# S5 rotate-back stage: splitting the real and imaginary state into product terms that TensorE sums in PSUM, with the Vector, GpSimd and TensorE loops and scratch layout adjusted

A Trainium2 kernel in raw Bass, reviewed for correctness before it was run.

## The reference

~~~python
import math
import jax, jax.numpy as jnp
from jax import lax
import numpy as np
D_MODEL = 1024
BATCH = 1
SEQ = 256
DEPTH = 1
N_META = 16
S5_GROUP = 16
S5_GROUPS = 32
S5_WIDTH = S5_GROUP * S5_GROUPS
S5_STATE = 64
DT_MIN = 0.001
DT_MAX = 0.1
HG_HEADS = 4
HG_HEAD_DIM = 128
HG_WIDTH = HG_HEADS * HG_HEAD_DIM
CHUNK = 64
N_BRANCH = 2
IN_WIDTH = S5_WIDTH + 4 * HG_WIDTH + N_BRANCH * D_MODEL
IN_SPLITS = (S5_WIDTH, S5_WIDTH + HG_WIDTH, S5_WIDTH + 2 * HG_WIDTH,
             S5_WIDTH + 3 * HG_WIDTH, S5_WIDTH + 4 * HG_WIDTH)
N_EXPERTS = 32
TOP_K = 4
D_EXPERT = D_MODEL
SWIGLU_ALPHA = 1.702
SWIGLU_LIMIT = 7.0
MOE_BLOCK = 256
EPS = 1e-6
kernel_name = "hybrid_s5_hgrn2_moe_meta"
def rmsnorm(x, gain):
    x32 = x.astype(jnp.float32)
    y = x32 * lax.rsqrt(jnp.mean(x32 * x32, axis=-1, keepdims=True) + EPS)
    return (y * gain.astype(jnp.float32)).astype(x.dtype)
def s5_mixer(u, lam_re, lam_im, log_dt, b_re, b_im, c_re, c_im, d_skip, w_glu):
    f32 = jnp.float32
    bsz, seq_len, _ = u.shape
    u32 = u.astype(f32).reshape(bsz, seq_len, S5_GROUPS, S5_GROUP)
    lam = lax.complex(lam_re.astype(f32), lam_im.astype(f32))
    dt = jnp.exp(log_dt.astype(f32))[:, None]
    lam_bar = jnp.exp(lam * dt)
    b_mat = lax.complex(b_re.astype(f32), b_im.astype(f32))
    b_bar = ((lam_bar - 1.0) / lam)[:, :, None] * b_mat
    bu = jnp.einsum('gph,blgh->blgp', b_bar, u32.astype(jnp.complex64))
    a = jnp.broadcast_to(lam_bar, bu.shape)
    def combine(left, right):
        a_l, b_l = left
        a_r, b_r = right
        return a_r * a_l, a_r * b_l + b_r
    _, states = lax.associative_scan(combine, (a, bu), axis=1)
    c_mat = lax.complex(c_re.astype(f32), c_im.astype(f32))
    y = jnp.real(jnp.einsum('ghp,blgp->blgh', c_mat, states)) + d_skip.astype(f32) * u32
    y = jax.nn.gelu(y.reshape(bsz, seq_len, S5_WIDTH))
    return y * jax.nn.sigmoid(y @ w_glu.astype(f32))
def hgrn2_mixer(q, fpre, v, g, lb, gn_gain):
    f32 = jnp.float32
    bsz, seq_len, _ = q.shape
    f = lb + (1.0 - lb) * jax.nn.sigmoid(fpre.astype(f32))
    logf = jnp.log(f)
    k = 1.0 - f
    q = jax.nn.silu(q.astype(f32))
    v = v.astype(f32)
    pad = CHUNK - N_META
    def to_chunks(t):
        t = jnp.pad(t, ((0, 0), (pad, 0), (0, 0)))
        n_chunks = t.shape[1] // CHUNK
        t = t.reshape(bsz, n_chunks, CHUNK, HG_HEADS, HG_HEAD_DIM)
        return t.transpose(1, 0, 3, 2, 4)
    qc, kc, vc, lc = to_chunks(q), to_chunks(k), to_chunks(v), to_chunks(logf)
    bc = jnp.cumsum(lc, axis=3)
    causal = jnp.tril(jnp.ones((CHUNK, CHUNK), dtype=bool))[:, :, None]
    def step(state, inp):
        qi, ki, vi, bi = inp
        diff = bi[:, :, :, None, :] - bi[:, :, None, :, :]
        decay = jnp.exp(jnp.where(causal, diff, -jnp.inf))
        scores = jnp.einsum('bhid,bhjd,bhijd->bhij', qi, ki, decay)
        o = scores @ vi + jnp.einsum('bhid,bhde->bhie', qi * jnp.exp(bi), state)
        b_last = bi[:, :, -1:, :]
        state = (jnp.exp(b_last[:, :, 0, :, None]) * state
                 + jnp.einsum('bhjd,bhje->bhde', ki * jnp.exp(b_last - bi), vi))
        return state, o
    s0 = jnp.zeros((bsz, HG_HEADS, HG_HEAD_DIM, HG_HEAD_DIM), f32)
    _, o = lax.scan(step, s0, (qc, kc, vc, bc))
    o = o.transpose(1, 0, 3, 2, 4).reshape(bsz, -1, HG_HEADS, HG_HEAD_DIM)[:, pad:]
    o = o * lax.rsqrt(jnp.mean(o * o, axis=-1, keepdims=True) + EPS)
    o = o.reshape(bsz, seq_len, HG_WIDTH) * gn_gain.astype(f32)
    return o * jax.nn.silu(g.astype(f32))
def moe(xn, w_router, b_router, w_gate_up, b_gate_up, w_down, b_down):
    f32 = jnp.float32
    bsz, seq_len, d = xn.shape
    tokens = xn.reshape(-1, d)
    n_tok = tokens.shape[0]
    logits = (tokens @ w_router + b_router).astype(f32)
    top_logits, top_idx = lax.top_k(logits, TOP_K)
    top_w = jax.nn.softmax(top_logits, axis=-1)
    n_assign = n_tok * TOP_K
    flat_e = top_idx.reshape(-1).astype(jnp.int32)
    flat_tok = jnp.repeat(jnp.arange(n_tok, dtype=jnp.int32), TOP_K)
    flat_w = top_w.reshape(-1)
    order = jnp.argsort(flat_e)
    sorted_e = flat_e[order]
    counts = jnp.bincount(flat_e, length=N_EXPERTS).astype(jnp.int32)
    padded = (counts + MOE_BLOCK - 1) // MOE_BLOCK * MOE_BLOCK
    padded_end = jnp.cumsum(padded)
    padded_start = padded_end - padded
    start = jnp.cumsum(counts) - counts
    rank = jnp.arange(n_assign, dtype=jnp.int32) - start[sorted_e]
    dest = padded_start[sorted_e] + rank
    n_blocks = -(-n_assign // MOE_BLOCK) + N_EXPERTS
    n_rows = n_blocks * MOE_BLOCK
    row_tok = jnp.full((n_rows,), n_tok, dtype=jnp.int32).at[dest].set(flat_tok[order])
    row_w = jnp.zeros((n_rows,), f32).at[dest].set(flat_w[order])
    block_start = jnp.arange(n_blocks, dtype=jnp.int32) * MOE_BLOCK
    block_e = jnp.minimum(jnp.searchsorted(padded_end, block_start, side='right'), N_EXPERTS - 1)
    tokens_pad = jnp.concatenate([tokens, jnp.zeros((1, d), tokens.dtype)], axis=0)
    x_rows = tokens_pad[row_tok].reshape(n_blocks, MOE_BLOCK, d)
    def expert_block(args):
        xb, e = args
        gu = xb @ w_gate_up[e] + b_gate_up[e]
        gate = jnp.minimum(gu[:, ::2], SWIGLU_LIMIT)
        up = jnp.clip(gu[:, 1::2], -SWIGLU_LIMIT, SWIGLU_LIMIT)
        glu = gate * jax.nn.sigmoid(gate * SWIGLU_ALPHA)
        return ((up + 1.0) * glu) @ w_down[e] + b_down[e]
    y_rows = lax.map(expert_block, (x_rows, block_e)).reshape(n_rows, d)
    y = jax.ops.segment_sum(y_rows * row_w[:, None].astype(y_rows.dtype), row_tok,
                            num_segments=n_tok + 1)[:n_tok]
    return y.reshape(bsz, seq_len, d).astype(xn.dtype)
def setup_inputs(seed: int = 0) -> dict:
    key = jax.random.key(seed)
    ks = jax.random.split(key, 32)
    f32 = jnp.float32
    nrm = lambda k, shape, scale: jax.random.normal(k, shape, f32) * scale
    L_ = DEPTH
    x = jax.random.normal(ks[0], (BATCH, SEQ, D_MODEL), f32)
    meta_tokens = nrm(ks[1], (N_META, D_MODEL), 1.0)
    norm1_gain = 1.0 + nrm(ks[2], (L_, D_MODEL), 0.02)
    w_in = nrm(ks[3], (L_, D_MODEL, IN_WIDTH), D_MODEL ** -0.5)
    s5_lambda_re = -0.5 * jnp.exp(nrm(ks[4], (L_, S5_GROUPS, S5_STATE), 0.01))
    s5_lambda_im = (jnp.pi * jnp.arange(S5_STATE, dtype=f32))[None, None, :] + nrm(ks[5], (L_, S5_GROUPS, S5_STATE), 0.01)
    s5_log_dt = jax.random.uniform(ks[6], (L_, S5_GROUPS), f32, math.log(DT_MIN), math.log(DT_MAX))
    s5_b_re = nrm(ks[7], (L_, S5_GROUPS, S5_STATE, S5_GROUP), (2 * S5_GROUP) ** -0.5)
    s5_b_im = nrm(ks[8], (L_, S5_GROUPS, S5_STATE, S5_GROUP), (2 * S5_GROUP) ** -0.5)
    s5_c_re = nrm(ks[9], (L_, S5_GROUPS, S5_GROUP, S5_STATE), (2 * S5_STATE) ** -0.5)
    s5_c_im = nrm(ks[10], (L_, S5_GROUPS, S5_GROUP, S5_STATE), (2 * S5_STATE) ** -0.5)
    s5_d = nrm(ks[11], (L_, S5_GROUPS, S5_GROUP), 1.0)
    s5_w_glu = nrm(ks[12], (L_, S5_WIDTH, S5_WIDTH), S5_WIDTH ** -0.5)
    hgrn_lb_logits = nrm(ks[13], (L_ + 1, HG_WIDTH), 0.1)
    hgrn_norm_gain = 1.0 + nrm(ks[14], (L_, HG_WIDTH), 0.02)
    w_branch_s5 = nrm(ks[15], (L_, S5_WIDTH, D_MODEL), S5_WIDTH ** -0.5)
    w_branch_hgrn = nrm(ks[16], (L_, HG_WIDTH, D_MODEL), HG_WIDTH ** -0.5)
    w_out = nrm(ks[17], (L_, D_MODEL, D_MODEL), D_MODEL ** -0.5)
    norm2_gain = 1.0 + nrm(ks[18], (L_, D_MODEL), 0.02)
    w_router = nrm(ks[19], (L_, D_MODEL, N_EXPERTS), D_MODEL ** -0.5)
    b_router = nrm(ks[20], (L_, N_EXPERTS), 0.01)
    w_gate_up = nrm(ks[21], (L_, N_EXPERTS, D_MODEL, 2 * D_EXPERT), D_MODEL ** -0.5)
    b_gate_up = nrm(ks[22], (L_, N_EXPERTS, 2 * D_EXPERT), 0.01)
    w_down = nrm(ks[23], (L_, N_EXPERTS, D_EXPERT, D_MODEL), D_EXPERT ** -0.5)
    b_down = nrm(ks[24], (L_, N_EXPERTS, D_MODEL), 0.01)
    final_norm_gain = 1.0 + nrm(ks[25], (D_MODEL,), 0.02)
    return {"x": x, "meta_tokens": meta_tokens, "norm1_gain": norm1_gain, "w_in": w_in,
            "s5_lambda_re": s5_lambda_re, "s5_lambda_im": s5_lambda_im, "s5_log_dt": s5_log_dt,
            "s5_b_re": s5_b_re, "s5_b_im": s5_b_im, "s5_c_re": s5_c_re, "s5_c_im": s5_c_im,
            "s5_d": s5_d, "s5_w_glu": s5_w_glu, "hgrn_lb_logits": hgrn_lb_logits,
            "hgrn_norm_gain": hgrn_norm_gain, "w_branch_s5": w_branch_s5, "w_branch_hgrn": w_branch_hgrn,
            "w_out": w_out, "norm2_gain": norm2_gain, "w_router": w_router, "b_router": b_router,
            "w_gate_up": w_gate_up, "b_gate_up": b_gate_up, "w_down": w_down, "b_down": b_down,
            "final_norm_gain": final_norm_gain}
def reference(x, meta_tokens, norm1_gain, w_in, s5_lambda_re, s5_lambda_im, s5_log_dt,
              s5_b_re, s5_b_im, s5_c_re, s5_c_im, s5_d, s5_w_glu, hgrn_lb_logits,
              hgrn_norm_gain, w_branch_s5, w_branch_hgrn, w_out, norm2_gain, w_router, b_router,
              w_gate_up, b_gate_up, w_down, b_down, final_norm_gain):
    f32 = jnp.float32
    bsz = x.shape[0]
    meta = jnp.broadcast_to(meta_tokens[None].astype(x.dtype), (bsz, N_META, D_MODEL))
    h = jnp.concatenate([meta, x], axis=1)
    lower_bounds = jnp.cumsum(jax.nn.softmax(hgrn_lb_logits.astype(f32), axis=0), axis=0)
    for l in range(DEPTH):
        xn = rmsnorm(h, norm1_gain[l])
        proj = xn @ w_in[l]
        u, q, fpre, v, og, gates = jnp.split(proj, IN_SPLITS, axis=-1)
        y_s5 = s5_mixer(u, s5_lambda_re[l], s5_lambda_im[l], s5_log_dt[l], s5_b_re[l], s5_b_im[l],
                        s5_c_re[l], s5_c_im[l], s5_d[l], s5_w_glu[l])
        y_hg = hgrn2_mixer(q, fpre, v, og, lower_bounds[l], hgrn_norm_gain[l])
        gate_s5, gate_hg = jnp.split(jax.nn.sigmoid(gates.astype(f32)), N_BRANCH, axis=-1)
        merged = (gate_s5 * (y_s5 @ w_branch_s5[l].astype(f32))
                  + gate_hg * (y_hg @ w_branch_hgrn[l].astype(f32)))
        h = h + merged.astype(h.dtype) @ w_out[l]
        h = h + moe(rmsnorm(h, norm2_gain[l]), w_router[l], b_router[l], w_gate_up[l],
                    b_gate_up[l], w_down[l], b_down[l])
    y = rmsnorm(h, final_norm_gain)[:, N_META:]
    return y
_drawn_inputs = setup_inputs
def setup_inputs(seed=0):
    import zlib
    import numpy as np
    out = dict(_drawn_inputs(seed))
    spreads = {}
    factors = {'s5_lambda_re': 200.0,
     'hgrn_lb_logits': 3.065,
     'hgrn_norm_gain': 2.841,
     'b_gate_up': 8.0,
     'b_down': 8.0,
     'final_norm_gain': 21.922,
     's5_lambda_im': 27.776,
     's5_log_dt': 31.496,
     's5_b_re': 34.928,
     's5_b_im': 52.752,
     's5_c_re': 27.056,
     's5_c_im': 25.032}
    for name, (base, spread) in spreads.items():
        noise = np.random.default_rng([zlib.crc32(name.encode()), seed]).standard_normal(out[name].shape)
        drawn = base * np.exp(spread * noise) if base else spread * noise
        out[name] = __import__('jax').numpy.asarray(drawn.astype(out[name].dtype))
    for name, factor in factors.items():
        out[name] = (out[name] * factor).astype(out[name].dtype)
    return out
~~~

## The kernel before

This version passed the check below.

Parts that the change does not touch are left out, as marked.

~~~python
from contextlib import ExitStack
import numpy as np
import concourse.bass as bass
from concourse import mybir
F32 = mybir.dt.float32
I32 = mybir.dt.int32
U32 = mybir.dt.uint32
ALU = mybir.AluOpType
ACT = mybir.ActivationFunctionType
AX = mybir.AxisListType.X
P = 128
META, SEQ = 16, 256
TOK = META + SEQ
D = 1024
KD = D // P
W5 = 512
KW = W5 // P
HEADS = 4
STATES = 32 * 64
ST = STATES // P
TT = SEQ // P
E = 32
TOPK = 4
LATE = 5
SLOTS = 64
EXTRA = 16
ITEMS = E + EXTRA
PIECES = 12
DOWN = PIECES - KD
PC = 2048
EPS = 1e-6
LIMIT = 7.0
LEVELS = [64, 32, 16, 8, 4, 2, 1]
MAGIC = 1.5 * 2.0 ** 23
TWO_PI = 6.2831850
GELU_C = 2 * 0.7978845608028654
C_ID, C_TRI, C_MASK = 0, P, 2 * P
C_T = C_MASK + len(LEVELS) * 64
C_IE = C_T + TOK
C_IS = C_IE + E
C_GC = C_IS + SLOTS
C_GB = C_GC + 2
C_PI = C_GB + 2
C_SEL = C_PI + 1
C_ALL = C_SEL + META
def shape_constants():
# ... lines 47 to 50 left out
    for n, m in enumerate(LEVELS):
# ... lines 52 to 54 left out
        c[:, C_MASK + 64 * n:C_MASK + 64 * (n + 1)] = same & left
    c[:, C_T:C_T + TOK] = np.arange(TOK)
    c[:, C_IE:C_IE + E] = np.arange(E)
    c[:, C_IS:C_IS + SLOTS] = np.arange(SLOTS)
# ... lines 59 to 64 left out
def build(nc, a, out):
    with ExitStack() as ctx:
        def sb(name, shape, dt=F32):
            return ctx.enter_context(nc.sbuf_tensor(name, shape, dt))
        def sem(name):
            return ctx.enter_context(nc.semaphore(name))
# ... lines 71 to 95 left out
        tri = cst[:, C_TRI:C_TRI + P]
        steps = cst[:, C_T:C_T + TOK]
        iota_e = cst[:, C_IE:C_IE + E]
        iota_s = cst[:, C_IS:C_IS + SLOTS]
        L0 = PIECES * PC
        xnT = at(ringf, L0, KD, TOK)
        uT = at(ringf, L0 + 2176, KW, TOK)
        v_a = at(ringf, L0 + 3264, TT, W5)
        v_m = ringf[0:META, L0 + 4288:L0 + 4288 + W5]
        ogT = at(ringf, L0 + 4800, KW, SEQ)
        blk = at(ringf, L0 + 5824, 4, 4, P)
        win = [at(ringf, s * 4096, KD, 512) for s in range(2)]
        qT = at(ringf, 4 * PC, KW, SEQ)
        kT = at(ringf, 4 * PC + 1024, KW, TOK)
        bT = at(ringf, 4 * PC + 2112, KW, TOK)
        xmn = ringf[0:META, 4 * PC:4 * PC + D]
        xm = ringf[0:META, 4 * PC + 1024:4 * PC + 1024 + D]
        s5r = at(ringf[0:ST], 4 * PC + 2112, 8, P)
        s5q = at(ringf[0:ST], 4 * PC + 3136, 3, P)
        B0 = 6 * PC
        NT = TOK
        turns = at(ringf, B0, NT)
        rnd = at(ringf, B0 + NT, NT)
        absf = at(ringf, B0 + 2 * NT, NT)
        frac = [at(ringf, B0 + (3 + i) * NT, NT) for i in range(2)]
        sinT = [at(ringf, B0 + (5 + i) * NT, NT) for i in range(2)]
        cosT = [at(ringf, B0 + (7 + i) * NT, NT) for i in range(2)]
        rot = [at(ringf, B0 + (9 + i) * NT, NT) for i in range(4)]
        zre = at(ringf, B0 + 13 * NT, NT)
        zim = at(ringf, B0 + 14 * NT, NT)
        xre = [at(ringf, B0 + (15 + i) * NT, NT) for i in range(2)]
        xim = [at(ringf, B0 + (17 + i) * NT, NT) for i in range(2)]
        H0 = B0 + 19 * NT
        bre = at(ringf, H0, ST, 16)
        bim = at(ringf, H0 + 256, ST, 16)
        bb = [at(ringf, H0 + 512 + 256 * i, ST, 16) for i in range(4)]
        bz = at(ringf, H0 + 1536, 2, 4, P)
        cn = at(ringf, H0 + 2560, 2, 4, 64)
        cz = at(ringf, H0 + 3072, 2, 4, P)
        xs = at(ringf, H0 + 4096, D)
        xs2 = at(ringf, H0 + 5120, D)
        v_parts = xs[:, 0:W5]
        pool_rot = [at(ringf, H0 + 6144 + i * NT, NT) for i in range(2)]
        M0 = B0
        y5 = at(ringf, M0, KW, SEQ)
        yt = at(ringf, M0 + 1024, KW, SEQ)
        g5 = at(ringf, M0 + 2048, KW, SEQ)
        fT = at(ringf, M0 + 3072, KW, TOK)
        sg = at(ringf, M0 + 4160, KW, SEQ)
        bc = at(ringf, M0 + 5184, 1024)
        kc = at(ringf, M0 + 6208, 1024)
        dec = at(ringf, M0 + 7232, 1024)
        qk = at(ringf, M0 + 8256, 1024)
        stot = at(ringf, M0 + 9280, 8, P)
        tmpl = at(ringf, M0 + 10304, 8, 64)
        qe = at(ringf, M0 + 3072, 1024)
        dgs = at(ringf, M0 + 1024, 1024)
        kh = at(ringf, M0 + 10816, KW, 144)
        eb = at(ringf, M0 + 1024, 1024)
        khT = at(ringf, M0 + 4160, KW, P)
        khTm = ringf[0:META, M0 + 4672:M0 + 4672 + W5]
        st0 = at(ringf, M0 + 5184, KW, P)
        st1 = at(ringf, M0 + 5696, KW, P)
        o2 = at(ringf, M0 + 7232, 1024)
        yh = at(ringf, M0 + 8256, KW, SEQ)
        orn = at(ringf, M0 + 6208, 1024)
        w_out = at(ringf, 0, KD, D)
# ... lines 163 to 185 left out
        ps = [ctx.enter_context(nc.psum_tensor(f"ps{i}", [P, 512], F32)) for i in range(8)]
# ... lines 187 to 191 left out
        cnt, cx, first = (rout[0:E, 348 + j:349 + j] for j in range(3))
        neg = rout[0:E, 352:352 + P]
        oh = rout[0:E, 480:480 + ITEMS + 2]
        ohc = rout[0:E, 530:530 + EXTRA]
        j3 = rout[0:E, 578:626]
        half = rout[0:1, 626:628]
        slT = rout[0:E, 640:640 + SEQ]
        wtT = rout[0:E, 896:896 + SEQ]
        islot = at(rout, 1152, TT, ITEMS + 2)
        iwt = at(rout, 1256, TT, ITEMS + 2)
        slot, wt = ([table[:, t, 0:E] for t in range(TT)] for table in (islot, iwt))
        s = {}
        for n in """consts xload0 xload1 meta rows s5rows bload cload glu_w branch5_w branchh_w out_w expert_rows
                    router_w router_b lastgain win0 win1 out_stored
                    ones_set xs_ready turned_x xnT_ready turned_m
                    rows_turned s5rows_turned s5cols_ready s5r_exp s5r_ang s5r_sin s5r_v
                    bz_ready b_turned b_laid c_turned c_laid
                    proj proj_free bu bu_free ph rounded sines scanned xs5 ysum
                    gelu_in gelu_sig g5_ready glu_mm glu_sig f_sig q_sig og_sig f_ready logf
                    kq_ready decay_in decay_out level_in level_mm level_used diag_mm
                    eb_in eb_out kh_in kh_exp kh_ready kh_turned khT_ready st_mm st1_ready stot_ready
                    qe_ready o_mm o2_ready ms_mm yh_ready y5_ready gate_sig br_mm mrg_ready wo_mm
                    x2_ready logit_mm logits_in exped mask_ready
                    rank_mm slot_ready tr_mm cnt_ready start_mm oh_ready item_mm idx_ready
                    rms_out ohb_used mixed sum_turned sumT_ready wrt_ready inv_ready count_ready og_used xim5 pool_turned parts_mm parts_ready diag_ready inv_mm
                    pick_ready gathered xg_ready gate_in gate_sg h_done
                    ct_mm ct_ready ysl_ready comb0 comb1 added0 added1 piece_used w_last
                    acol dch ach w_gate w_up pad_zero ohb_ready h_turned hT_ready w_pickw var_in root_out""".split():
            s[n] = sem(n)
        landed = [sem(f"landed{i}") for i in range(PIECES)]
        x_d = a["x"].rearrange("b (t p) d -> p (b t) d", p=P)
        win_d = a["w_in"].rearrange("l (k p) n -> p (l k) n", p=P)
        gu_d = a["w_gate_up"].rearrange("l e (k p) n -> p (l e k) n", p=P)
        dn_d = a["w_down"].rearrange("l e (k p) n -> p (l e k) n", p=P)
        GROUPS = [0, 2, 1, 3, 4, 5, 6, 7, 8]
        NG = len(GROUPS)
        V_GROUP = 3
        SUM_PARTS = (NG, 0)
        PROJ = [(n, m) for n in range(NG) for m in range(3 if GROUPS[n] == V_GROUP else 4)]
        PROJ.insert(PROJ.index((V_GROUP + 1, 1)), SUM_PARTS)
        def up_piece(q, e, i):
            q.dma_start(ring[:, i:i + 1, :], gu_d[:, bass.ds(e * KD + i, 1), :]).then_inc(landed[i], 16)
        def down_piece(q, e, j, place):
            q.dma_start(ring[:, bass.ds(place * DOWN + (KD + j), 1), :].rearrange("p a (c n) -> p (a c) n", c=2),
                        dn_d[:, bass.ds(e * KD + 2 * j, 2), :]).then_inc(landed[KD + j], 16)
        block = ctx.enter_context(nc.Block())
        @block.sync
        def _(sp):
            for t in range(TT):
# ... lines 241 to 265 left out
            down_piece(sp, 0, 3, 1)
            sp.wait_ge(s["og_used"], 1)
            down_piece(sp, 0, 2, 1)
            sp.wait_ge(landed[KD + 3], 16)
# ... lines 270 to 299 left out
                for j in range(DOWN):
                    if j == 0:
                        sp.wait_ge(s["piece_used"], (v + 1) * PIECES)
                    else:
                        sp.wait_ge(landed[KD + j], (v + 2) * 16)
                    down_piece(sp, e, j, (v + 1) % 2)
            with sp.Fori(0, n_early) as v:
                load_up(v, expert_of(v + 1), v + 2)
                load_down(v, expert_of(v + 2))
            load_up(n_early, expert_of(n_early + 1), n_early + 2)
            with sp.Fori(0, LATE) as q:
                v = sp.snap(n_early + q)
                load_up(v + 1, expert_of(v + 2), v + 2)
                load_down(v, expert_of(v + 2))
            for t in range(TT):
                sp.wait_ge(s["w_last"], t + 1)
                sp.dma_start(out.rearrange("b (t p) d -> p (b t) d", p=P)[:, t, :], x2[:, t, :]).then_inc(s["out_stored"], 16)
            sp.wait_ge(s["out_stored"], 16 * TT)
        @block.gpsimd
        def _(pool):
            nc.gpsimd.memset(ones[:, :], 1.0).then_inc(s["ones_set"], 1)
            z = slice(META, TOK)
            for i in range(ST):
                pool.wait_ge(s["scanned"], i + 1)
                if i >= 1:
                    pool.wait_ge(s["xim5"], i)
                if i >= 2:
                    pool.wait_ge(s["ysum"], i - 1)
                nc.gpsimd.tensor_tensor(out=pool_rot[0][:, z], in0=zre[:, z], in1=sinT[i % 2][:, z], op=ALU.mult)
                nc.gpsimd.tensor_tensor(out=pool_rot[1][:, z], in0=zim[:, z], in1=cosT[i % 2][:, z], op=ALU.mult)\
                    .then_inc(s["pool_turned"], 1)
                pool.wait_ge(s["pool_turned"], i + 1)
                nc.gpsimd.tensor_tensor(out=xim[i % 2][:, z], in0=pool_rot[0][:, z], in1=pool_rot[1][:, z], op=ALU.add)\
                    .then_inc(s["xim5"], 1)
            pool.wait_ge(s["mrg_ready"], 4)
            for q in range(1, 4):
                nc.gpsimd.memset(ohb[32 * q:32 * q + 32, :], 0.0)
                nc.gpsimd.memset(bgu[32 * q:32 * q + 32, :], 0.0)
                last = nc.gpsimd.memset(bdn[32 * q:32 * q + 32, :], 0.0)
            last.then_inc(s["pad_zero"], 1)
        @block.scalar
        def _(act):
            n_ach = [0]
            def link(ins):
                n_ach[0] += 1
                ins.then_inc(s["ach"], 1)
                act.wait_ge(s["ach"], n_ach[0])
            def f(o, i, fn, **k):
                return nc.scalar.activation(o, i, fn, **k)
            act.dma_start(cst[:, :], a["shape_consts"]).then_inc(s["consts"], 16)
            act.dma_start(s5r[:, 0, :], a["s5_lambda_re"].rearrange("l (i g) p -> (l i) (g p)", g=2)).then_inc(s["s5rows"], 16)
            act.dma_start(s5r[:, 1, :], a["s5_lambda_im"].rearrange("l (i g) p -> (l i) (g p)", g=2)).then_inc(s["s5rows"], 16)
            act.dma_start(small[0:ST, 0:2], a["s5_log_dt"].rearrange("l (i g) -> (l i) g", g=2)).then_inc(s["s5rows"], 16)
            act.dma_start(bre, a["s5_b_re"].rearrange("l (i g) p h -> (g p) (l i) h", g=2)).then_inc(s["bload"], 16)
            act.dma_start(bim, a["s5_b_im"].rearrange("l (i g) p h -> (g p) (l i) h", g=2)).then_inc(s["bload"], 16)
            act.dma_start(cn[:, 0], a["s5_c_re"].rearrange("l (t g) h p -> (g h) (l t) p", t=4)).then_inc(s["cload"], 16)
            act.dma_start(cn[:, 1], a["s5_c_im"].rearrange("l (t g) h p -> (g h) (l t) p", t=4)).then_inc(s["cload"], 16)
# ... lines 357 to 373 left out
            def sines_of(i):
                act.wait_ge(s["rounded"], i + 1)
                if i >= 2:
                    act.wait_ge(s["xs5"], i - 1)
                    act.wait_ge(s["xim5"], i - 1)
                f(sinT[i % 2], frac[i % 2], ACT.Sin, scale=-TWO_PI)
                if i >= 1:
                    act.wait_ge(s["sines"], i)
                link(f(absf, frac[i % 2], ACT.Abs))
                f(cosT[i % 2], absf, ACT.Sin, scale=-TWO_PI, bias=zero_c[:, 1:2]).then_inc(s["sines"], 1)
            n_proj = [0]
            def proj_copy(dst, rows=P):
# ... lines 386 to 447 left out
            act.wait_ge(s["ms_mm"], 1)
            f(rms[:, 0:8], ps[7][:, 0:8], ACT.Sqrt, scale=1.0 / P, bias=zero_c[:, 2:3]).then_inc(s["rms_out"], 1)
            gate_sigmoids(2)
            gate_sigmoids(3)
            for t in range(TT):
                for b in range(2):
                    act.wait_ge(s["sum_turned"], 2 * t + b + 1)
                    f(sumT[:, 4 * b:4 * b + 4, t * P:(t + 1) * P], ps[4 + 2 * t + b][:, :].rearrange("p (a n) -> p a n", a=4),
                      ACT.Copy).then_inc(s["sumT_ready"], 1)
                root(4 + t, small[:, 32 + t:33 + t])
                act.wait_ge(s["inv_ready"], t + 1)
                f(x2[:, t, :], x[:, t, :], ACT.Identity, scale=small[:, 34 + t:35 + t]).then_inc(s["x2_ready"], 1)
            act.wait_ge(s["logits_in"], TT)
            for t in range(TT):
                f(ex[t], lg[t], ACT.Exp, bias=nmx[t]).then_inc(s["exped"], 1)
            act.wait_ge(s["count_ready"], 1)
            n_items = act.value_load(idx[0:1, ITEMS:ITEMS + 1], min_val=E, max_val=ITEMS)
            def combine_parts(w):
# ... lines 466 to 477 left out
        def _(pe):
            def mm(o, l, r, start, stop):
                return nc.tensor.matmul(o, l, r, start=start, stop=stop, skip_group_check=True)
            def tr(o, i, n=P):
                return nc.tensor.transpose(o, i, ident[0:n, 0:n])
            def keep_warm(n, bank=5):
                for _ in range(n):
                    mm(ps[bank][:, 0:P], ones[:, :], ones[:, :], True, True)
            pe.wait_ge(s["ones_set"], 1)
            keep_warm(30, 7)
# ... lines 488 to 500 left out
            def proj_tile(n, m):
                q = n_proj[0]
                n_proj[0] += 1
                if (n, m) == SUM_PARTS:
                    pe.wait_ge(s["proj_free"], PROJ.index((V_GROUP, 2)) + 1)
                    mm(ps[q % 2][0:META, :], cst[:, C_SEL:C_SEL + META], v_parts, True, True).then_inc(s["proj"], 1)
                    return
                g = GROUPS[n]
# ... lines 509 to 512 left out
                for k in range(KD):
                    if g == V_GROUP and m == 2:
                        last = mm(ps[q % 2][32 * (k % 4):32 * (k % 4 + 1), :], xnT[:, k, 0:32], win[n % 2][:, k, :],
                                  k < 4, k >= 4)
                    elif g == V_GROUP:
                        lo, hi = ((META, META + P), (META + P, TOK))[m]
                        last = mm(ps[q % 2][0:hi - lo, :], xnT[:, k, lo:hi], win[n % 2][:, k, :], k == 0, k == KD - 1)
                    else:
                        lo = 0 if g in (0, 2) else META
                        last = mm(ps[q % 2][:, 0:TOK - lo], win[n % 2][:, k, m * P:(m + 1) * P], xnT[:, k, lo:TOK],
                                  k == 0, k == KD - 1)
                last.then_inc(s["proj"], 1)
            def bu(i):
                if i >= 2:
                    pe.wait_ge(s["bu_free"], i - 1)
                r = 32 * (i % 4)
                for c in range(2):
                    last = mm(ps[2 + 2 * (i % 2) + c][:, 0:TOK], blk[r:r + 32, c, i // 4, :], uT[r:r + 32, i // 4, :], True, True)
                last.then_inc(s["bu"], 1)
            def y_of(i):
                pe.wait_ge(s["xs5"], i + 1)
                pe.wait_ge(s["xim5"], i + 1)
                r, t = 32 * (i % 4), i // 4
                o = ps[6 + t // 2][r:r + 32, (t % 2) * SEQ:(t % 2 + 1) * SEQ]
                mm(o, blk[:, 2, t, r:r + 32], xre[i % 2][:, META:TOK], True, False)
                mm(o, blk[:, 3, t, r:r + 32], xim[i % 2][:, META:TOK], False, True).then_inc(s["ysum"], 1)
            keep_warm(5, 7)
            pe.wait_ge(s["xnT_ready"], 1)
            for m in range(3):
                proj_tile(0, m)
            pe.wait_ge(s["s5r_v"], 2)
            for j, row in enumerate((4, 5, 2, 3)):
                last = tr(ps[7][:, j * ST:(j + 1) * ST], s5r[:, row, :], ST)
            last.then_inc(s["s5rows_turned"], 1)
            proj_tile(0, 3)
            pe.wait_ge(s["bz_ready"], 1)
            for c in range(2):
                for t in range(4):
                    last = tr(ps[2 + c][:, t * P:(t + 1) * P], bz[:, c, t, :])
            last.then_inc(s["b_turned"], 1)
            for c in range(2):
                for t in range(4):
                    last = tr(ps[4 + c][:, t * P:(t + 1) * P], cz[:, c, t, :])
            last.then_inc(s["c_turned"], 1)
            tiles = PROJ[4:]
            pe.wait_ge(s["b_laid"], 1)
            pe.wait_ge(s["proj_free"], 4)
            bu(0)
            pe.wait_ge(s["c_laid"], 1)
            bu(1)
# ... lines 563 to 611 left out
            for h in range(HEADS):
                for c in range(TT):
                    j = 2 * h + c
                    o = ps[4 + j // 4][:, (j % 4) * P:(j % 4 + 1) * P]
                    mm(o, (st0, st1)[c][:, h, :], qe[:, j * P:(j + 1) * P], j % 4 == 0, False)
                    last = mm(o, v_a[:, c, h * P:(h + 1) * P], stot[:, j, :], False, j % 4 == 3)
            last.then_inc(s["o_mm"], 1)
            def branch(br, b):
# ... lines 620 to 635 left out
            branch(0, 1)
            pe.wait_ge(s["diag_ready"], 1)
            for b in range(2):
                last = mm(ps[6 + b][:, :], ones[:, :], dgs[:, 512 * b:512 * b + 512], True, True)
            last.then_inc(s["inv_mm"], 1)
            branch(0, 2)
            branch(0, 3)
# ... lines 643 to 653 left out
            def turn_sum(t, b):
                pe.wait_ge(s["mixed"], 2 * t + b + 1)
                for k in range(4):
                    last = tr(ps[4 + 2 * t + b][:, k * P:(k + 1) * P], x[:, t, (4 * b + k) * P:(4 * b + k + 1) * P])
                last.then_inc(s["sum_turned"], 1)
            def logit_parts(t):
                pe.wait_ge(s["sumT_ready"], 2 * t + 2)
                o = [ps[t][E * q:E * (q + 1), 0:P] for q in range(4)]
                for k in range(KD):
                    last = mm(o[k % 4], wrt[:, k, :], sumT[:, k, t * P:(t + 1) * P], k < 4, k >= 4)
                last.then_inc(s["parts_mm"], 1)
            def turn_logits(t):
                pe.wait_ge(s["parts_ready"], t + 1)
                tr(ps[4 + 2 * t][:, 0:P], lgq[:, t, :]).then_inc(s["logit_mm"], 1)
            pe.wait_ge(s["out_w"], 16)
# ... lines 669 to 674 left out
            turn_sum(1, 0)
            pe.wait_ge(s["wrt_ready"], 1)
            logit_parts(0)
            turn_sum(1, 1)
# ... lines 679 to 682 left out
            pe.wait_ge(s["mask_ready"], 1)
            mm(ps[0][:, 0:E], tri, mask[0], True, True)
            mm(ps[1][:, 0:E], tri, mask[1], True, False)
            mm(ps[1][:, 0:E], ones[:, :], mask[0], False, True)
            for t in range(TT):
                last = mm(ps[2][0:E, 0:1], mask[t], ones[:, 0:1], t == 0, t == TT - 1)
# ... lines 689 to 695 left out
            pe.wait_ge(s["cnt_ready"], 1)
            mm(ps[2][0:E, 1:2], tri[0:E, 0:E], cx, True, True)
            mm(ps[2][0:1, 2:3], ones[0:E, 0:1], cx, True, True).then_inc(s["start_mm"], 1)
            def gather(w):
                pe.wait_ge(s["pick_ready"], w + 1)
# ... lines 701 to 724 left out
            for t in range(TT):
# ... lines 726 to 728 left out
                mm(o[:, 64:64 + EXTRA], wtT[:, t * P:(t + 1) * P], further, True, True)
            mm(ps[7][0:1, 0:EXTRA], cst[0:E, C_PI:C_PI + 1], further, True, True).then_inc(s["item_mm"], 1)
            pe.wait_ge(s["expert_rows"], 32)
            turn_last(1)
            pe.wait_ge(s["count_ready"], 1)
            n_items = pe.value_load(idx[0:1, ITEMS:ITEMS + 1], min_val=E, max_val=ITEMS)
            n_pairs = pe.value_load(idx[0:1, ITEMS + 2:ITEMS + 3], min_val=E // 2, max_val=ITEMS // 2)
            def item(w, odd):
# ... lines 737 to 755 left out
                for h in range(2):
                    last = mm(ps[2][SLOTS * h:SLOTS * (h + 1), :], ohb, bdn[:, 512 * h:512 * h + 512], True, False)
                last.then_inc(s["ohb_used"], 1)
                pe.wait_ge(s["hT_ready"], w + 1)
                for k in range(KD):
# ... lines 761 to 763 left out
                    for h in range(2):
                        last = mm(ps[2][SLOTS * h:SLOTS * (h + 1), :], hT[:, k % 4, k // 4, :],
                                  wv[:, 512 * h:512 * h + 512],
                                  False, k == KD - 1)
                    if k % 2 == 1:
                        last.then_inc(s["piece_used"], 1)
# ... lines 770 to 776 left out
        def _(dve):
            n_dch = [0]
            V = nc.vector
# ... lines 780 to 785 left out
            def ts(o, i, s1, s2, op0, op1=None):
                return V.tensor_scalar(o, i, s1, s2, op0, op1) if op1 is not None else V.tensor_scalar(o, i, s1, None, op0)
            def stt(o, i0, sc, i1, op0, op1):
                return V.scalar_tensor_tensor(out=o, in0=i0, scalar=sc, in1=i1, op0=op0, op1=op1)
            def wide(col, n):
                return col.unsqueeze(2).to_broadcast([col.shape[0], col.shape[1], n])
            MU, AD, SU = ALU.mult, ALU.add, ALU.subtract
# ... lines 793 to 820 left out
            R = lambda j: s5r[:, j, :]
# ... lines 822 to 826 left out
            link(ts(R(6), R(3), float(1 / (2 * np.pi)), MAGIC, MU, AD))
            link(ts(R(6), R(6), MAGIC, None, SU))
            c1 = 6.28125
            c2 = float(np.float32(2 * np.pi - c1) // 2 ** -19 * 2 ** -19)
            c3 = float(2 * np.pi - c1 - c2)
            for c in (c1, c2, c3):
                link(stt(R(3), R(6), -c, R(3), MU, AD))
            link(ts(R(5), R(3), float(1 / (2 * np.pi)), 0.5, MU, ALU.min))
            ts(R(5), R(5), -0.5, None, ALU.max).then_inc(s["s5r_ang"], 1)
# ... lines 836 to 838 left out
            link(tt(R(7), R(7), R(4), MU))
            link(stt(R(7), R(7), -2.0, R(4), MU, AD))
            link(ts(R(7), R(7), -1.0, None, AD))
            link(tt(R(6), R(6), R(4), MU))
# ... lines 843 to 852 left out
            link(tt(q3, R(7), R(1), MU))
            link(tt(q2, q2, q3, SU))
            tt(R(3), q2, q1, MU).then_inc(s["s5r_v"], 1)
            dve.wait_ge(s["s5rows_turned"], 1)
# ... lines 857 to 864 left out
            link(tt(bb[3], bim, cr, MU))
            tt(bb[0], bb[0], bb[1], SU)
            link(tt(bb[2], bb[2], bb[3], AD))
            for c in range(2):
# ... lines 869 to 876 left out
            def fraction(i):
# ... lines 878 to 880 left out
                link(ts(rnd, turns, MAGIC, None, AD))
                stt(frac[i % 2], rnd, MAGIC, turns, SU, SU).then_inc(s["rounded"], 1)
            fraction(0)
            dve.wait_ge(s["b_turned"], 1)
            for c in range(2):
                last = V.tensor_copy(blk[:, c, :, :], ps[2 + c][:, :].rearrange("p (a n) -> p a n", a=4))
            last.then_inc(s["b_laid"], 1)
            dve.wait_ge(s["c_turned"], 1)
            for c in range(2):
                last = V.tensor_copy(blk[:, 2 + c, :, :], ps[4 + c][:, :].rearrange("p (a n) -> p a n", a=4))
            last.then_inc(s["c_laid"], 1)
            fraction(1)
            for i in range(ST):
                re, im = ps[2 + 2 * (i % 2)][:, 0:TOK], ps[3 + 2 * (i % 2)][:, 0:TOK]
                sn, co = sinT[i % 2], cosT[i % 2]
                if i >= 1:
                    dve.wait_ge(s["xs5"], i)
                dve.wait_ge(s["bu"], i + 1)
                dve.wait_ge(s["sines"], i + 1)
                tt(rot[0], re, co, MU)
                tt(rot[1], im, sn, MU)
                tt(rot[2], im, co, MU)
                link(tt(rot[3], re, sn, MU))
                tt(rot[0], rot[0], rot[1], AD).then_inc(s["bu_free"], 1)
                link(tt(rot[2], rot[2], rot[3], SU))
                r = s5c[:, 0, i:i + 1].to_broadcast([P, TOK])
                if i >= 1:
                    dve.wait_ge(s["xim5"], i)
                V.tensor_tensor_scan(zre, r, rot[0], 0.0, MU, AD)
                V.tensor_tensor_scan(zim, r, rot[2], 0.0, MU, AD).then_inc(s["scanned"], 1)
                dve.wait_ge(s["scanned"], i + 1)
                z = slice(META, TOK)
                if i >= 2:
                    dve.wait_ge(s["ysum"], i - 1)
                tt(rot[0][:, z], zre[:, z], co[:, z], MU)
                link(tt(rot[1][:, z], zim[:, z], sn[:, z], MU))
                tt(xre[i % 2][:, z], rot[0][:, z], rot[1][:, z], SU).then_inc(s["xs5"], 1)
                if i + 2 < ST:
                    fraction(i + 2)
            dve.wait_ge(s["ysum"], ST)
            for t in range(KW):
                last = stt(y5[:, t, :], uT[:, t, META:TOK], pcol[:, 28 + t:29 + t],
                           ps[6 + t // 2][:, (t % 2) * SEQ:(t % 2 + 1) * SEQ], MU, AD)
            link(last)
            link(tt(yt, y5, y5, MU))
            link(ts(yt, yt, 0.044715, 1.0, MU, AD))
            tt(yt, yt, y5, MU).then_inc(s["gelu_in"], 1)
            tt(small[:, 16:20], pcol[:, 20:24], pcol[:, 16:20], SU).then_inc(s["acol"], 1)
            dve.wait_ge(s["gelu_sig"], 1)
            tt(g5, y5, yt, MU).then_inc(s["g5_ready"], 1)
            dve.wait_ge(s["q_sig"], 1)
            tt(qT, qT, sg, MU).then_inc(s["kq_ready"], 1)
            dve.wait_ge(s["acol"], 2)
            link(ts(small[:, 24:28], small[:, 20:24], -1.0, 1.0, MU, AD))
            dve.wait_ge(s["f_sig"], 1)
            for h in range(HEADS):
                last = ts(fT[:, h, :], fT[:, h, :], small[:, 24 + h:25 + h], small[:, 20 + h:21 + h], MU, AD)
            last.then_inc(s["f_ready"], 1)
            dve.wait_ge(s["f_ready"], 1)
            link(ts(kT, fT, -1.0, 1.0, MU, AD))
            dve.wait_ge(s["glu_sig"], 1)
            tt(y5, g5, sg, MU).then_inc(s["y5_ready"], 1)
            V.tensor_copy(kc.rearrange("p (a n) -> p a n", a=KW), kT[:, :, META:TOK]).then_inc(s["kq_ready"], 1)
            dve.wait_ge(s["og_sig"], 1)
            for h in range(HEADS):
                link(stt(ogT[:, h, :], ogT[:, h, :], pcol[:, 24 + h:25 + h], yt[:, h, :], MU, MU))
            dve.wait_ge(s["logf"], 1)
            chunk = ((0, META), (META, META + P), (META + P, TOK))
            one = ones[:, 0:1]
            dve.wait_ge(s["ones_set"], 1)
# ... lines 951 to 954 left out
            for lo, hi in chunk[:2]:
                last = tt(kh[:, :, lo:hi], bT[:, :, hi - 1:hi].to_broadcast([P, HEADS, hi - lo]), bT[:, :, lo:hi], SU)
            last.then_inc(s["kh_in"], 1)
            V.tensor_copy(bc.rearrange("p (a n) -> p a n", a=KW), bT[:, :, META:TOK]).then_inc(s["eb_in"], 1)
            def level_decay(n):
                m = LEVELS[n]
# ... lines 961 to 964 left out
                mid = b[:, :, m - 1:m].to_broadcast([P, 1024 // (2 * m), m])
                tt(d[:, :, 0:m], mid, b[:, :, 0:m], SU)
                tt(d[:, :, m:2 * m], b[:, :, m:2 * m], mid, SU).then_inc(s["decay_in"], 1)
            dve.wait_ge(s["eb_in"], 1)
            level_decay(0)
# ... lines 970 to 1011 left out
            for h in range(HEADS):
                last = stt(st1[:, h, :], st0[:, h, :], eb[:, h * SEQ + P - 1:h * SEQ + P], ps[7][:, h * P:(h + 1) * P], MU, AD)
            last.then_inc(s["st1_ready"], 1)
            for b in range(2):
                dve.wait_ge(s["o2_ready"], b + 1)
                last = tt(orn[:, 512 * b:512 * b + 512], ps[4 + b][:, :],
                          ogT[:, 2 * b:2 * b + 2, :].rearrange("p a b -> p (a b)"), MU)
            last.then_inc(s["og_used"], 1)
            def merge(br, b):
                dve.wait_ge(s["gate_sig"], 2 * br + 2)
# ... lines 1022 to 1025 left out
            link(merge(0, 0))
            dve.wait_ge(s["rms_out"], 1)
            link(V.reciprocal(rms[:, 8:16], rms[:, 0:8]))
            tt(dgs.rearrange("p (a n) -> p a n", a=8), wide(rms[:, 8:16], P), ident.unsqueeze(1).to_broadcast([P, 8, P]), MU)\
                .then_inc(s["diag_ready"], 1)
            merge(0, 1)
            dve.wait_ge(s["inv_mm"], 1)
            for b in range(2):
                tt(yh[:, 2 * b:2 * b + 2, :], orn[:, 512 * b:512 * b + 512].rearrange("p (a n) -> p a n", a=2),
# ... lines 1035 to 1044 left out
            def second_norm(t):
                link(V.tensor_tensor_reduce(x2[:, t, :], x[:, t, :], x[:, t, :], 1.0, 0.0, MU, AD, small[:, 32 + t:33 + t]))
                ts(small[:, 32 + t:33 + t], small[:, 32 + t:33 + t], 1.0 / D, EPS, MU, AD).then_inc(s["var_in"], 1)
                dve.wait_ge(s["root_out"], 4 + t)
                V.reciprocal(small[:, 34 + t:35 + t], small[:, 32 + t:33 + t]).then_inc(s["inv_ready"], 1)
            def take_parts(t):
                dve.wait_ge(s["parts_mm"], t + 1)
                V.tensor_copy(lgq[:, t, :], ps[t][:, 0:P]).then_inc(s["parts_ready"], 1)
            def sum_parts(t):
                dve.wait_ge(s["logit_mm"], t + 1)
                return V.tensor_reduce(ex[t], ps[4 + 2 * t][:, 0:P].rearrange("p (q e) -> p e q", q=4), AX, AD)
            dve.wait_ge(s["router_w"], 16)
            tt(wrt, wrt, wide(gain2, E), MU).then_inc(s["wrt_ready"], 1)
            for t in range(TT):
                for b in range(2):
                    add_mixers(t, b).then_inc(s["mixed"], 1)
                dve.wait_ge(s["mixed"], 2 * t + 2)
                if t == 1:
                    take_parts(0)
                second_norm(t)
            sum_parts(0)
            take_parts(1)
            dve.wait_ge(s["inv_ready"], TT)
            dve.wait_ge(s["router_b"], 16)
            link(sum_parts(1))
            both = range(TT)
            link([stt(lg[t], ex[t], small[:, 34 + t:35 + t], brt, MU, AD) for t in both][-1])
            def picks(w):
                for t in range(TT):
# ... lines 1074 to 1081 left out
            for k in range(1, TOPK):
                last = [stt(mask[t], iota_e, ixf[t][:, k:k + 1], mask[t], ALU.is_equal, AD) for t in both][-1]
                if k < TOPK - 1:
                    link(last)
# ... lines 1086 to 1119 left out
            ts(idx[0:1, ITEMS + 3:ITEMS + 4], half[:, 0:1], 2.0, float(E - LATE - 2), MU, AD)
            ts(idx[0:1, ITEMS:ITEMS + 1], half[:, 0:1], 2.0, float(E), MU, AD).then_inc(s["count_ready"], 1)
            js, ja, jb = j3[:, 0:EXTRA], j3[:, 16:32], j3[:, 32:48]
            link(ts(js, iota_e[0:E, 0:EXTRA], first, None, SU))
# ... lines 1124 to 1154 left out
            with dve.Fori(0, n_items) as w:
# ... lines 1156 to 1159 left out
                dve.wait_ge(s["w_gate"], w + 1)
                stt(up, up, 1.0, gt, AD, MU).then_inc(s["w_up"], 1)
                dve.wait_ge(s["w_up"], w + 1)
                dve.wait_ge(s["gate_sg"], w + 1)
# ... lines 1164 to 1173 left out
                last.then_inc(s["w_pickw"], 1)
                dve.wait_ge(s["ohb_used"], w + 1)
                expert_of(w + 1).then_inc(s["ohb_ready"], 1)
                take_gathered(w + 1)
# ... lines 1178 to 1181 left out
            for t in range(TT):
# ... lines 1183 to 1185 left out
                link(V.reciprocal(small[:, 42 + t:43 + t], small[:, 40 + t:41 + t]))
                stt(x2[:, t, :], x[:, t, :], small[:, 42 + t:43 + t], fgain, MU, MU).then_inc(s["w_last"], 1)
_INS = ["x", "meta_tokens", "norm1_gain", "w_in", "s5_lambda_re", "s5_lambda_im", "s5_log_dt", "s5_b_re",
        "s5_b_im", "s5_c_re", "s5_c_im", "s5_d", "s5_w_glu", "hgrn_lb_logits", "hgrn_norm_gain", "w_branch_s5",
        "w_branch_hgrn", "w_out", "norm2_gain", "w_router", "b_router", "w_gate_up", "b_gate_up", "w_down",
        "b_down", "final_norm_gain"]
def kernel(**inputs):
# ... lines 1193 to 1198 left out
    for n, v in arrays.items():
        feeds[f"in_{n}"] = v
        views[n] = nc.dram_tensor(f"in_{n}", v.shape, mybir.dt.from_np(v.dtype), kind="ExternalInput").ap()
    out = nc.dram_tensor("out_0", (1, SEQ, D), F32, kind="ExternalOutput").ap()
# ... lines 1203 to 1206 left out
~~~

## The change

After the scan, each state tile is rotated back and multiplied by the C matrices. The new version stops forming `xre` and `xim` explicitly: VectorE writes `re_cos` and a negated `re_sin`, GpSimd writes `im_sin` and `im_cos`, and TensorE adds the four products in one accumulation group. This removes a dependent subtract on VectorE, a dependent add on GpSimd and the `pool_turned` handshake. The two new GpSimd buffer pairs take scratch space that held the normalised input rows earlier in the kernel.

~~~diff
--- before.py
+++ after.py
@@ -122,10 +122,10 @@
         cosT = [at(ringf, B0 + (7 + i) * NT, NT) for i in range(2)]
         rot = [at(ringf, B0 + (9 + i) * NT, NT) for i in range(4)]
         zre = at(ringf, B0 + 13 * NT, NT)
         zim = at(ringf, B0 + 14 * NT, NT)
-        xre = [at(ringf, B0 + (15 + i) * NT, NT) for i in range(2)]
-        xim = [at(ringf, B0 + (17 + i) * NT, NT) for i in range(2)]
+        re_cos = [at(ringf, B0 + (15 + i) * NT, NT) for i in range(2)]
+        re_sin = [at(ringf, B0 + (17 + i) * NT, NT) for i in range(2)]
         H0 = B0 + 19 * NT
         bre = at(ringf, H0, ST, 16)
         bim = at(ringf, H0 + 256, ST, 16)
         bb = [at(ringf, H0 + 512 + 256 * i, ST, 16) for i in range(4)]
@@ -134,9 +134,10 @@
         cz = at(ringf, H0 + 3072, 2, 4, P)
         xs = at(ringf, H0 + 4096, D)
         xs2 = at(ringf, H0 + 5120, D)
         v_parts = xs[:, 0:W5]
-        pool_rot = [at(ringf, H0 + 6144 + i * NT, NT) for i in range(2)]
+        im_sin = [at(ringf, H0 + 4096 + i * NT, NT) for i in range(2)]
+        im_cos = [at(ringf, H0 + 5120 + i * NT, NT) for i in range(2)]
         M0 = B0
         y5 = at(ringf, M0, KW, SEQ)
         yt = at(ringf, M0 + 1024, KW, SEQ)
         g5 = at(ringf, M0 + 2048, KW, SEQ)
@@ -212,9 +213,9 @@
                     eb_in eb_out kh_in kh_exp kh_ready kh_turned khT_ready st_mm st1_ready stot_ready
                     qe_ready o_mm o2_ready ms_mm yh_ready y5_ready gate_sig br_mm mrg_ready wo_mm
                     x2_ready logit_mm logits_in exped mask_ready
                     rank_mm slot_ready tr_mm cnt_ready start_mm oh_ready item_mm idx_ready
-                    rms_out ohb_used mixed sum_turned sumT_ready wrt_ready inv_ready count_ready og_used xim5 pool_turned parts_mm parts_ready diag_ready inv_mm
+                    rms_out ohb_used mixed sum_turned sumT_ready wrt_ready inv_ready count_ready og_used xim5 parts_mm parts_ready diag_ready inv_mm
                     pick_ready gathered xg_ready gate_in gate_sg h_done
                     ct_mm ct_ready ysl_ready comb0 comb1 added0 added1 piece_used w_last
                     acol dch ach w_gate w_up pad_zero ohb_ready h_turned hT_ready w_pickw var_in root_out""".split():
             s[n] = sem(n)
@@ -320,17 +321,12 @@
             nc.gpsimd.memset(ones[:, :], 1.0).then_inc(s["ones_set"], 1)
             z = slice(META, TOK)
             for i in range(ST):
                 pool.wait_ge(s["scanned"], i + 1)
-                if i >= 1:
-                    pool.wait_ge(s["xim5"], i)
                 if i >= 2:
                     pool.wait_ge(s["ysum"], i - 1)
-                nc.gpsimd.tensor_tensor(out=pool_rot[0][:, z], in0=zre[:, z], in1=sinT[i % 2][:, z], op=ALU.mult)
-                nc.gpsimd.tensor_tensor(out=pool_rot[1][:, z], in0=zim[:, z], in1=cosT[i % 2][:, z], op=ALU.mult)\
-                    .then_inc(s["pool_turned"], 1)
-                pool.wait_ge(s["pool_turned"], i + 1)
-                nc.gpsimd.tensor_tensor(out=xim[i % 2][:, z], in0=pool_rot[0][:, z], in1=pool_rot[1][:, z], op=ALU.add)\
+                nc.gpsimd.tensor_tensor(out=im_sin[i % 2][:, z], in0=zre[:, z], in1=sinT[i % 2][:, z], op=ALU.mult)
+                nc.gpsimd.tensor_tensor(out=im_cos[i % 2][:, z], in0=zim[:, z], in1=cosT[i % 2][:, z], op=ALU.mult)\
                     .then_inc(s["xim5"], 1)
             pool.wait_ge(s["mrg_ready"], 4)
             for q in range(1, 4):
                 nc.gpsimd.memset(ohb[32 * q:32 * q + 32, :], 0.0)
@@ -533,10 +529,12 @@
                 pe.wait_ge(s["xs5"], i + 1)
                 pe.wait_ge(s["xim5"], i + 1)
                 r, t = 32 * (i % 4), i // 4
                 o = ps[6 + t // 2][r:r + 32, (t % 2) * SEQ:(t % 2 + 1) * SEQ]
-                mm(o, blk[:, 2, t, r:r + 32], xre[i % 2][:, META:TOK], True, False)
-                mm(o, blk[:, 3, t, r:r + 32], xim[i % 2][:, META:TOK], False, True).then_inc(s["ysum"], 1)
+                mm(o, blk[:, 2, t, r:r + 32], re_cos[i % 2][:, META:TOK], True, False)
+                mm(o, blk[:, 2, t, r:r + 32], re_sin[i % 2][:, META:TOK], False, False)
+                mm(o, blk[:, 3, t, r:r + 32], im_sin[i % 2][:, META:TOK], False, False)
+                mm(o, blk[:, 3, t, r:r + 32], im_cos[i % 2][:, META:TOK], False, True).then_inc(s["ysum"], 1)
             keep_warm(5, 7)
             pe.wait_ge(s["xnT_ready"], 1)
             for m in range(3):
                 proj_tile(0, m)
@@ -911,11 +909,10 @@
                 dve.wait_ge(s["scanned"], i + 1)
                 z = slice(META, TOK)
                 if i >= 2:
                     dve.wait_ge(s["ysum"], i - 1)
-                tt(rot[0][:, z], zre[:, z], co[:, z], MU)
-                link(tt(rot[1][:, z], zim[:, z], sn[:, z], MU))
-                tt(xre[i % 2][:, z], rot[0][:, z], rot[1][:, z], SU).then_inc(s["xs5"], 1)
+                tt(re_cos[i % 2][:, z], zre[:, z], co[:, z], MU)
+                stt(re_sin[i % 2][:, z], zim[:, z], -1.0, sn[:, z], MU, MU).then_inc(s["xs5"], 1)
                 if i + 2 < ST:
                     fraction(i + 2)
             dve.wait_ge(s["ysum"], ST)
             for t in range(KW):
~~~

## The check

The check is the build for the chip, then a run in the instruction-level simulator with its race detector on. The run must end, and the outputs must be finite and agree with the reference within bounds. The ways it can end:

A. it passes
B. a data race: two accesses to the same memory (SBUF, PSUM or DRAM) that nothing orders, a PSUM bank conflict among them
C. a semaphore race: a wait that different increments can meet, or an increment or clear that is not ordered with a wait and can change what the wait sees
D. deadlock or hang: instructions wait on each other for ever, whether the build finds the cycle, the simulator stops, or the run times out
E. NaN or inf turns up in an output or on the way
F. wrong values: finite, but they differ from the reference by more than the check allows
G. a read of memory that was never written or still holds another tile's data, or an access out of bounds
H. the build refuses the kernel: no space, an operand or instruction that the hardware rules do not allow, or a check of the builder such as low-precision accumulation
I. the chip stops the program with an error

## The review, before the run

**Algebra.** The old form was `blk2·(zre·co − zim·sn) + blk3·(zre·sn + zim·co)`. The new one issues four matmuls with `blk[:, 2]` on `re_cos` and `re_sin`, and `blk[:, 3]` on `im_sin` and `im_cos`. The minus sign sits in `stt(re_sin..., -1.0, sn, MU, MU)`. The result is the same up to fp32 rounding.

**PSUM group.** The flags run True/False, False/False, False/False, False/True on one 32-row quadrant of `ps[6 + t // 2]`. Only the first matmul clears bits, as before. Tiles `t` and `t+1` share the bank in disjoint columns and run one after the other. Safe.

**Semaphores.** `xim5` and `xs5` each rise once per trip, 16 in all, now on the second product of each pair. Both engines take instructions in order, so the first product is done too. `y_of(i)` waits for `i + 1` on both.
- Reuse of the parity buffers is held by `wait_ge(s["ysum"], i - 1)` on both VectorE and GpSimd.
- `zre`/`zim` are rewritten only after `dve.wait_ge(s["xim5"], i)`. `sinT`/`cosT` are rewritten only after `xs5` and `xim5` reach `i - 1`.
- GpSimd no longer reads its own output, so dropping `pool_turned` is sound. No wait lacks an increment and the change adds no wait, so no deadlock appears.

**Re-cut scratch.** `re_cos` and `re_sin` take the old `xre`/`xim` addresses and lifetimes. `im_sin` and `im_cos` moved:
- `im_sin[0]` is H0+4096..4368 and `im_sin[1]` is H0+4368..4640. With `z = 16:272`, the bytes written are columns 4112..4368 and 4384..4640.
- `im_cos` is H0+5120..5664, inside `xs2`.
- The old `pool_rot` started at H0+6144 = 23600. Four rows of 272 need 1088 columns and only 976 remain before `L0` = 24576, which explains the move.

The first use of `xs`/`xs2` as normalised rows ends before the `xnT` projections, and therefore before `bu(0)` and the first scan. The later `M0` tenants (`stot`, `tmpl`, `kh`) should come after all `ysum`. Neither is a concern.

**Least trusted place: `v_parts = xs[:, 0:W5]`.** This second tenant of `xs` occupies H0+4096..4608. It covers all of `im_sin[0]` and most of `im_sin[1]`. It holds the four partial sums of the meta rows of V between tile `(V_GROUP, 2)` and `SUM_PARTS`, where TensorE reads it: `mm(ps[q % 2][0:META, :], cst[:, C_SEL:C_SEL + META], v_parts, ...)`.

That falls inside the scan loop:
- `PROJ` has 36 entries, and four are issued before `bu(0)`. `(V_GROUP, 2)` is index 14 and `SUM_PARTS` is index 16, so they are places 10 and 12 of `tiles = PROJ[4:]`.
- Thirty-two remaining tiles over 16 states suggest two per trip, which puts the window near trips 5 and 6. The interleaving loop itself is not shown.
- `bu` runs about two states ahead, so the scans for those trips can already proceed.

GpSimd writes `im_sin` in every trip, waiting only on `scanned` and `ysum`. Neither says that the partials have not yet been copied or have been consumed. The TensorE wait on `proj_free` orders the copy before the sum, but does nothing about GpSimd.

A `y_of` earlier in TensorE's order covers older GpSimd writes, and a later `bu` covers newer ones. The trips in flight between them are unordered against the copy into `v_parts` or against TensorE's read of it. Either order also damages data: products overwrite V partials, or V partials overwrite products awaiting `y_of`. The old `pool_rot` lay outside `xs`, so this overlap is new.

**Other.** Shapes are [128, 256] throughout and all operands are fp32 in SBUF on the same partitions. GpSimd touches no PSUM. No unwritten columns are read, since TensorE reads only `META:TOK`.

Chances: A 7%, B 83%, C 1%, D 1%, E 1%, F 5%, G 1%, H 1%, I 0%.

Forecast: B

## The result

The version failed with a data race.

~~~text
RaceCondition: Single-core race (core 0)
WRITE(ring) without proper synchronization with prior op READ(ring) which is PE instruction #269, but this WRITE is only synchronized with PE instructions through #264.
Prior Instruction I-1353 :  PE Matmult out=[dt.float32@ps7_set+32768:[[512, 32], [1, 256]]] in=[dt.float32@ring_set+21568:[[32768, 128], [1, 256]], dt.float32@ring_set+32256:[[32768, 128], [1, 32]]] start_tensor_calc=False stop_tensor_calc=False tile_size=(128, 32) tile_position=(0, 64) 
Current Instruction I-844 : ACT Activation wait:S[proj]>=15 out=[dt.float32@ring_set+21552:[[32768, 128], [1, 512]]] in=[dt.float32@ps0_set:[[512, 128], [1, 512]], 0, 1, 0] func=ActivationFunctionType.Copy  update:S[proj_free]++1
~~~

## The repair

A later version passed the same check. Against the failing version:

~~~diff
--- before.py
+++ after.py
@@ -129,20 +129,20 @@
         bre = at(ringf, H0, ST, 16)
         bim = at(ringf, H0 + 256, ST, 16)
         bb = [at(ringf, H0 + 512 + 256 * i, ST, 16) for i in range(4)]
         bz = at(ringf, H0 + 1536, 2, 4, P)
         cn = at(ringf, H0 + 2560, 2, 4, 64)
         cz = at(ringf, H0 + 3072, 2, 4, P)
         xs = at(ringf, H0 + 4096, D)
         xs2 = at(ringf, H0 + 5120, D)
         v_parts = xs[:, 0:W5]
-        im_sin = [at(ringf, H0 + 4096 + i * NT, NT) for i in range(2)]
-        im_cos = [at(ringf, H0 + 5120 + i * NT, NT) for i in range(2)]
+        im_sin = [at(ringf, H0 + 5120 + i * NT, NT) for i in range(2)]
+        im_cos = [at(ringf, H0 + 5664 + i * NT, NT) for i in range(2)]
         M0 = B0
         y5 = at(ringf, M0, KW, SEQ)
         yt = at(ringf, M0 + 1024, KW, SEQ)
         g5 = at(ringf, M0 + 2048, KW, SEQ)
         fT = at(ringf, M0 + 3072, KW, TOK)
         sg = at(ringf, M0 + 4160, KW, SEQ)
         bc = at(ringf, M0 + 5184, 1024)
         kc = at(ringf, M0 + 6208, 1024)
         dec = at(ringf, M0 + 7232, 1024)
~~~

## Why

**The overlap.** `v_parts = xs[:, 0:W5]` still has work to do during the scan loop. The change put `im_sin` at `H0 + 4096 + i * NT`, which is the start of `xs`.

- `B0` is 6·2048 = 12288, and `H0` is 12288 + 19·272 = 17456, so `xs` and `v_parts` begin at 21552.
- `v_parts` covers 21552..22064, in all 128 partitions.
- `im_sin[0][:, META:TOK]` is 21568..21824, all of it inside `v_parts`.
- `im_sin[1][:, META:TOK]` is 21840..22096, of which 224 columns lie inside.

**The two accesses in the message.** The write is the ScalarE copy to `ring_set+21552`, 512 columns from `ps0`, with `wait:S[proj]>=15`. The 15th `proj` increment belongs to `PROJ[14]`: three groups of four give 12, then (3,0), (3,1), (3,2). So this copy moves tile `(V_GROUP, 2)` into `v_parts`, and 14 % 2 = 0 gives `ps0`.

The read is at `ring_set+21568`, which is `im_sin[0]` from column `META`. Its weights are at 32256. `blk` starts at 24576 + 5824 = 30400, so `blk[:, 3, t, r]` is 31936 + 128t + r. That gives t = 2 and r = 64, which is state 10. The even parity, `ps7`, the tile position (0, 64) and the False/False flags all agree with the third matmul of `y_of(10)`.

**Why nothing orders them.** The copy's wait on `proj` covers TensorE only through #264, and the read is #269, later in TensorE's order. TensorE waits on `xs5` and `xim5` before this read, neither of which is raised by the copy. By the message, ScalarE had no wait that reached `ysum` for this state. The copy may therefore land before or after the read. The simulator met the read first and reported the pair.

The version before had `xim` at `B0 + 17*NT` and `pool_rot` from H0+6144, both clear of `v_parts`.

**The repair.** `im_sin` moves to H0+5120..5664, off H0+4096..4608. That is the cure: the two tenants no longer share a byte, so no ordering is needed. It does not merely silence the checker.

The `im_cos` line moves because `im_sin` took its place. It now spans H0+5664..6208, running 64 columns past `xs2` into space that `pool_rot` used to hold and ending at 23664, below `L0` = 24576. The repaired version passed, so the remaining sharing with `xs2` raised no report.

**Not settled.** The run stopped at its first report. It does not show whether GpSimd's write of `im_sin` also raced with the copy or with the `SUM_PARTS` read, nor whether any value came out wrong in that run. The projection interleaving and the body of `proj_copy` are left out, so the exact waits in ScalarE's order rest on the message.

## On a chip

The fault would be real on a chip: the Trainium skill's page "Trainium Architecture — The Big Picture" says that engines run in parallel and are ordered only by semaphores, so the ScalarE copy could replace all 256 columns of state 10's `im_sin` product before TensorE reads it. That would give finite but wrong S5 sums. How often the order would go wrong is not shown.

## The review in hindsight

The forecast was right, and the deciding step was to take `v_parts` as a second, later tenant of `xs` and compare its range with `im_sin`. The clause "V partials overwrite products awaiting `y_of`" names the hazard of the reported pair.

Two details differ from what was reported. "Thirty-two remaining tiles over 16 states suggest two per trip, which puts the window near trips 5 and 6" guessed at a loop that is left out. The weight address in the report gives state 10 instead. The review marked that loop as not shown, and the forecast did not depend on the guess.

The argument also centred on GpSimd: "GpSimd writes `im_sin` in every trip, waiting only on `scanned` and `ysum`". The pair reported first was the copy against TensorE's own read. TensorE's program order shows that one directly: any `y_of` issued after tile `(V_GROUP, 2)` and before TensorE waits on `proj_free` for that copy reads bytes that the copy writes, and the copy's wait on `proj` covers TensorE only up to that tile.

## What to carry to other kernels

When scratch is re-cut, list every name that aliases the new range, slices such as `v_parts` included, and find all the uses of each one, not just the first. Work out the start and end columns in numbers and compare them with the loop in which the new buffer is live. A wait on one engine's semaphore covers that engine no further than the instruction that raised it, so that wait alone does not order the write it releases against that engine's later reads. Moving a buffer to disjoint columns can cure such a race without a new wait, as in the repaired version, but the new columns need the same check against their other tenants.
